# A change to a kernel

A Trainium2 kernel in Tile for eight cores. Each change is traced through the code before it is run; then its result is given, and at the end why.

## The inputs

From the reference program:

~~~python
D_MODEL = 2048
BATCH = 1
SEQ = 256
DEPTH = 1
GLA_HEADS = 4
GLA_DK = D_MODEL // 2 // GLA_HEADS
GLA_DV = D_MODEL // GLA_HEADS
GLA_KEY_WIDTH = GLA_HEADS * GLA_DK
GLA_VAL_WIDTH = GLA_HEADS * GLA_DV
GLA_LOW_RANK = 16
GLA_TAU = 16.0
GLA_CHUNK = 64
GLA_NORM_EPS = 1e-5
LRU_WIDTH = D_MODEL
LRU_BLOCKS = 8
LRU_BLOCK = LRU_WIDTH // LRU_BLOCKS
LRU_C = 8.0
CONV_WIDTH = 4
D_FF = -(-8 * D_MODEL // (3 * 256)) * 256
N_BRANCHES = 2
DEEPNORM_ALPHA = (2 * DEPTH) ** 0.25
DEEPNORM_BETA = (8 * DEPTH) ** -0.25
LN_EPS = 1e-5
SPLIT_SIZES = (GLA_KEY_WIDTH, GLA_KEY_WIDTH, GLA_VAL_WIDTH, GLA_VAL_WIDTH, GLA_LOW_RANK,
               LRU_WIDTH, LRU_WIDTH, N_BRANCHES * D_MODEL)
SPLIT_POINTS = [sum(SPLIT_SIZES[:i + 1]) for i in range(len(SPLIT_SIZES) - 1)]
IN_COLS = sum(SPLIT_SIZES)
kernel_name = "hybrid_gla_rglru_deepnorm"
~~~

The reference program's inputs, by name, type and shape, before any split over the cores:

~~~text
x: bfloat16 [1, 256, 2048]
w_in: bfloat16 [1, 2048, 14352]
gla_w_alpha: bfloat16 [1, 16, 1024]
gla_b_alpha: bfloat16 [1, 1024]
gla_norm_g: bfloat16 [1, 512]
gla_w_o: bfloat16 [1, 2048, 2048]
conv_w: bfloat16 [1, 4, 2048]
conv_b: bfloat16 [1, 2048]
lru_w_a: bfloat16 [1, 8, 256, 256]
lru_b_a: bfloat16 [1, 2048]
lru_w_x: bfloat16 [1, 8, 256, 256]
lru_b_x: bfloat16 [1, 2048]
lru_lambda: bfloat16 [1, 2048]
rnn_w_o: bfloat16 [1, 2048, 2048]
w_out: bfloat16 [1, 2048, 2048]
ln1_g: bfloat16 [1, 2048]
ln1_b: bfloat16 [1, 2048]
w_gate_up: bfloat16 [1, 2048, 11264]
w_down: bfloat16 [1, 5632, 2048]
ln2_g: bfloat16 [1, 2048]
ln2_b: bfloat16 [1, 2048]
~~~

## The kernel

This version passes the check below.

~~~python
from contextlib import ExitStack
import numpy as np
import concourse.bass as bass
from concourse import mybir
from concourse.replica_groups import get_cc_xor_peer_info
BF = mybir.dt.bfloat16
F32 = mybir.dt.float32
AF = mybir.ActivationFunctionType
OP = mybir.AluOpType
ET = mybir.EngineType
ALPHA = 2.0 ** 0.25
M4 = ("core_a", "core_b")
M8 = ("core_a", "core_b", "hbm")
def input_shard_spec():
    return {
        "gla_w_alpha": (None, None, M4),
        "gla_b_alpha": (None, M4),
        "gla_norm_g": (None, "hbm"),
        "gla_w_o": (None, None, M8),
        "conv_w": (None, None, M8),
        "conv_b": (None, M8),
        "lru_w_a": (None, M8, None, None),
        "lru_b_a": (None, M8),
        "lru_w_x": (None, M8, None, None),
        "lru_b_x": (None, M8),
        "lru_lambda": (None, M8),
        "rnn_w_o": (None, None, M8),
        "w_out": (None, M8, None),
        "w_down": (None, M8, None),
    }
def kernel(tc, ins, outs):
    nc = tc.nc
    out = outs[0]
    G8 = [list(range(8))]
    V, S, P, T = nc.vector, nc.scalar, nc.gpsimd, nc.tensor
    es = ExitStack()
    with es:
        p0 = es.enter_context(tc.sbuf_pool(name="p0", bufs=1))
        ps = es.enter_context(tc.psum_pool(name="ps", bufs=1))
        def sb(shape, dt, name):
            return p0.tile(shape, dt, name=name)
        def bank(name, shape=(128, 512), dt=F32, tag="mm", bufs=6):
            return ps.tile(list(shape), dt, name=name, tag=tag, bufs=bufs)
        def small(name, shape, dt=F32):
            return bank(name, shape, dt, tag="sm", bufs=2)
        xT = sb([128, 16, 256], BF, "xT")
        wga = sb([128, 16, 256], BF, "wga")
        wgb = sb([128, 16, 256], BF, "wgb")
        wA = sb([128, 16, 256], BF, "wA")
        wB = sb([128, 16, 256], BF, "wB")
        wO = sb([128, 2, 2048], BF, "wO")
        wguA = sb([128, 8, 1408], BF, "wguA")
        qk2 = sb([128, 2, 2, 256], BF, "qk2")
        zs_ = sb([128, 2, 2048], BF, "zs_")
        sq_all = sb([8, 2, 256], BF, "sq_all")
        A_all = [sb([128, 8, 2, 128], BF, f"A_all{h}") for h in range(2)]
        B_all = [sb([128, 8, 2, 128], BF, f"B_all{h}") for h in range(2)]
        zr = [sb([128, 8, 256], BF, f"zr{h}") for h in range(2)]
        hT_all = [sb([128, 8, 2, 128], BF, f"hT_all{h}") for h in range(2)]
        cst = sb([128, 624], BF, "cst")
        identf = sb([128, 128], F32, "identf")
        onesb = sb([128, 1], BF, "onesb")
        sel = sb([8, 128], BF, "sel")
        avg = sb([128, 128], F32, "avg")
        mask = sb([128, 384], BF, "mask")
        rmask = sb([128, 512], F32, "rmask")
        vrow = sb([20, 128], BF, "vrow")
        vec = sb([128, 20], F32, "vec")
        lnp = sb([128, 4, 256], BF, "lnp")
        xo = sb([128, 2, 256], BF, "xo")
        tha = sb([128, 2, 256], BF, "tha")
        thb = sb([128, 2, 256], BF, "thb")
        epsg = sb([128, 1], F32, "epsg")
        eps4 = sb([128, 1], F32, "eps4")
        tiny = sb([128, 1], F32, "tiny")
        ident = cst[:, 0:128]
        w1 = ExitStack()
        pw = w1.enter_context(tc.sbuf_pool(name="pw", bufs=1))
        def sw(shape, dt, name):
            return pw.tile(shape, dt, name=name)
        wv = sw([128, 16, 256], BF, "wv")
        wlr = sw([128, 16, 16], BF, "wlr")
        wqk = sw([128, 16, 256], BF, "wqk")
        wrx = sw([128, 16, 256], BF, "wrx")
        wry = sw([128, 16, 256], BF, "wry")
        wg = sw([128, 16, 256], BF, "wg")
        wla = sw([128, 2, 256], BF, "wla")
        wlx = sw([128, 2, 256], BF, "wlx")
        walb = sw([33, 256], BF, "walb")
        x1 = ExitStack()
        px = x1.enter_context(tc.sbuf_pool(name="px", bufs=1))
        xs = px.tile([128, 2, 2048], BF, name="xs")
        es.enter_context(tc.manual_schedule(engines={ET.PE, ET.Activation, ET.SP, ET.Pool, ET.DVE}))
        dummy = sb([128, 512], BF, "dummy")
        V.memset(dummy[:], 0.0)
        w_in = ins["w_in"][0]
        x2 = ins["x"][0].rearrange("(t p) d -> p t d", p=128)
        sent = []
        why = mybir.DependencyInfo(mybir.DependencyClass.Sync, mybir.DependencyReason.DATA)
        def big(dst, src, ahead=4):
            d = nc.sync.dma_start(out=dst, in_=src)
            if len(sent) >= ahead:
                tc.add_manual_dep(d.ins, sent[-ahead].ins.name, why, reason="load window")
            sent.append(d)
            return d
        def xload(c):
            big(xs[:, :, c * 512:(c + 1) * 512], x2[:, :, c * 512:(c + 1) * 512], 8)
        import ml_dtypes
        cn = np.zeros((128, 624), np.float32)
        cn[:, 0:128] = np.eye(128)
        cn[:, 128:256] = np.triu(np.ones((128, 128)))
        cn[:, 256:384] = (np.arange(128)[:, None] % 16 == np.arange(128)[None] % 16) / 8.0
        cn[:, 496:512] = np.arange(128)[:, None] % 16 == np.arange(16)[None]
        d_id = nc.inline_tensor(cn[:, 0:128].astype(ml_dtypes.bfloat16), name="c_id")
        d_cn = nc.inline_tensor(cn[:, 128:624].astype(ml_dtypes.bfloat16), name="c_cn")
        nc.scalar.dma_start(out=cst[:, 0:128], in_=d_id[:, :])
        xload(0)
        xload(1)
        S.preload_act_table_set("natural_log_exp_and_others")
        pid = nc.partition_id()
        def wload(dst, off, n, step, k0, k1, c0=0):
            big(dst[:, k0:k1, c0:c0 + n],
                w_in[k0 * 128:k1 * 128, bass.ds(pid * step + off, n)].rearrange("(k p) c -> p k c", p=128))
        selt = np.zeros((8, 8, 128), np.float32)
        for c in range(8):
            selt[c, 2 * (c // 2):2 * (c // 2) + 2, :] = 1.0
        d_sel = nc.inline_tensor(selt.astype(ml_dtypes.bfloat16), name="c_sel")
        rows = {}
        nrow = 0
        def vload(nm, ap, n):
            nonlocal nrow
            rows[nm] = nrow
            P.dma_start(out=vrow[nrow:nrow + n, :], in_=ap)
            nrow += n
        vpid = nc.vector.partition_id()
        q_at = vpid % 2
        k_at = (vpid + 1) % 2
        qk_off = (pid // 2) * 256 + (pid % 2) * 1024
        for c in range(4):
            big(wqk[:, c * 4:c * 4 + 4, :],
                w_in[c * 512:(c + 1) * 512, bass.ds(qk_off, 256)].rearrange("(k p) c -> p k c", p=128), 8)
            if c < 2:
                xload(c + 2)
            if c == 1:
                nc.sync.dma_start(out=wlr[:], in_=w_in[:, 6144:6160].rearrange("(k p) c -> p k c", p=128))
        vload("lam", ins["lru_lambda"].rearrange("o (b p) -> (o b) p", p=128), 2)
        vload("cw", ins["conv_w"][0].rearrange("k (b p) -> (k b) p", p=128), 8)
        vload("cb", ins["conv_b"].rearrange("o (b p) -> (o b) p", p=128), 2)
        vload("ba", ins["lru_b_a"].rearrange("o (b p) -> (o b) p", p=128), 2)
        vload("bx", ins["lru_b_x"].rearrange("o (b p) -> (o b) p", p=128), 2)
        vload("ng", ins["gla_norm_g"].rearrange("o (b p) -> (o b) p", p=128), 2)
        P.dma_start(out=walb[0:16, :], in_=ins["gla_w_alpha"][0])
        P.dma_start(out=walb[16:32, :], in_=ins["gla_w_alpha"][0])
        P.dma_start(out=walb[32:33, :], in_=ins["gla_b_alpha"][:, :])
        P.dma_start(out=cst[:, 128:624], in_=d_cn[:, :])
        P.dma_start(out=sel[:], in_=d_sel[bass.ds(pid, 1), :, :].rearrange("o r c -> (o r) c"))
        for w, off in ((wrx, 6160), (wry, 8208), (wv, 2048), (wg, 4096), (wga, 10256), (wgb, 12304)):
            for k0 in range(0, 16, 4):
                wload(w, off, 256, 256, k0, k0 + 4)
            if w is wry:
                big(wla[:], ins["lru_w_a"][0, 0].rearrange("(k p) c -> p k c", p=128))
                big(wlx[:], ins["lru_w_x"][0, 0].rearrange("(k p) c -> p k c", p=128))
        later = []
        for w, nm in ((wB, "rnn_w_o"), (wA, "gla_w_o")):
            src = ins[nm][0].rearrange("(k p) c -> p k c", p=128)
            for k0 in range(0, 16, 4):
                later.append((w[:, k0:k0 + 4, :], src[:, k0:k0 + 4, :], 4))
        src = ins["w_out"][0].rearrange("(k p) c -> p k c", p=128)
        for n in range(4):
            later.append((wO[:, :, n * 512:(n + 1) * 512], src[:, :, n * 512:(n + 1) * 512], 4))
        small_at = len(later)
        wgu_src = ins["w_gate_up"][0]
        def gupair(dst, k0, d0):
            for k in range(2):
                for c0, off in ((0, 0), (704, 5632)):
                    yield (dst[:, d0 + k, c0:c0 + 704],
                           wgu_src[(k0 + k) * 128:(k0 + k + 1) * 128, bass.ds(pid * 704 + off, 704)], 6)
        for k0 in range(0, 8, 2):
            later += gupair(wguA, k0, k0)
        def pump(n, after=None):
            for dst, src, ahead in later[:n]:
                d = big(dst, src, ahead)
                if after is not None:
                    tc.add_manual_dep(d.ins, after.ins.name, why, reason="after the send's source")
                    after = None
            del later[:n]
        pump(5)
        V.tensor_copy(identf[:], ident)
        V.memset(onesb[:], 1.0)
        V.memset(epsg[:], 1e-5)
        V.memset(eps4[:], 4e-5)
        V.memset(tiny[:], 1.1e-19)
        V.memset(rmask[:], 1.0)
        V.memset(rmask[:, ::64], 0.0)
        V.memset(mask[:, 128:256], 1.0)
        xa = sb([128, 2, 256], F32, "xa")
        with tc.collective(
            replica_groups=G8, sems=25,
            shared_outs=[t[:] for t in (qk2, sq_all, *A_all, *B_all, *zr, *hT_all)],
        ) as cc:
            semi = iter(cc.sems)
            def send(dst, src, **kw):
                sem = next(semi)
                inc = cc.remote_dma_broadcast_einops(dst, src, remote_sem=sem, **kw)
                return lambda: cc.wait_inc(sem, inc, acquire=[dst])
            def xpose(c):
                for i, store in enumerate((V.tensor_copy, S.copy)):
                    k0 = c * 4 + i * 2
                    pt = bank(f"pt{c}{i}", (128, 2, 256), BF)
                    for kk in range(2):
                        for tt in range(2):
                            T.transpose(pt[:, kk, tt * 128:(tt + 1) * 128],
                                        xs[:, tt, (k0 + kk) * 128:(k0 + kk + 1) * 128], ident)
                    store(xT[:, k0:k0 + 2, :], pt[:])
            def proj(w, pb, k0=0, k1=16):
                for k in range(k0, k1):
                    for b in range(2):
                        m = T.matmul(pb[:, b, :], w[:, k, b * 128:(b + 1) * 128], xT[:, k, :],
                                     start=(k == 0 and b == 0), stop=(k == 15), skip_group_check=True)
                return m
            def pbank(name):
                return bank(name, (128, 2, 256))
            warm = bank("warm")
            for _ in range(8):
                T.matmul(warm[:], dummy[:, 0:128], dummy[:], start=True, stop=True)
            xpose(0)
            xpose(1)
            pqk = pbank("pqk")
            proj(wqk, pqk, 0, 4)
            xpose(2)
            proj(wqk, pqk, 4, 8)
            xpose(3)
            plt = small("plt", (128, 2, 16))
            for k in range(16):
                for t in range(2):
                    T.matmul(plt[:, t, :], xT[:, k, t * 128:(t + 1) * 128], wlr[:, k, :],
                             start=(k == 0 and t == 0), stop=(k == 15), skip_group_check=True)
            proj(wqk, pqk, 8, 16)
            v_sb = sw([128, 2, 256], BF, "v_sb")
            lr_sb = sw([128, 2, 2, 16], BF, "lr_sb")
            qkr = sw([128, 2, 256], BF, "qkr")
            S.copy(qkr[:, 0, :], pqk[:, 0, :])
            V.tensor_copy(qkr[:, 1, :], pqk[:, 1, :])
            qk_sem = next(semi)
            incs = set()
            for arm in tc.SwitchCoreId([ET.Pool], n=128):
                peer = get_cc_xor_peer_info(arm.logical, 1)
                cc.remote_dma(qk2[:, 1], qkr[:], remote_sem=qk_sem, pid=peer.peer_pid, routing_id=peer.peer_routing_id,
                              dma_engine_mask=peer.peer_dma_mask)
                incs.add(bin(peer.peer_dma_mask).count("1"))
            (inc,) = incs
            cc.wait_inc(qk_sem, inc, acquire=[qk2[:, 1]])
            x1.close()
            pt_ = w1.enter_context(tc.sbuf_pool(name="ptmp", bufs=1, reuse_waits="tile"))
            def sw(shape, dt, name):
                return pt_.tile(shape, dt, name=name)
            pv = small("pv", (128, 32), BF)
            T.transpose(pv[:, 0:nrow], vrow[0:nrow, :], cst[0:nrow, 0:nrow])
            V.tensor_copy(vec[:, 0:nrow], pv[:, 0:nrow])
            def col(nm, i=0):
                return vec[:, rows[nm] + i:rows[nm] + i + 1]
            def cols(nm, n):
                return vec[:, rows[nm]:rows[nm] + n]
            V.tensor_copy(lr_sb[:, :, 0, :], plt[:])
            V.tensor_sub(lr_sb[:, :, 1, :], plt[:], lr_sb[:, :, 0, :])
            V.tensor_copy(mask[:, 0:128], cst[:, 128:256])
            V.tensor_copy(mask[:, 256:384], cst[:, 128:256])
            V.tensor_copy(avg[:], cst[:, 256:384])
            spr = sw([128, 8, 2], F32, "spr")
            lam = cols("lam", 2)
            S.activation(spr[:, 0, :], lam, AF.Abs)
            S.activation(spr[:, 1, :], spr[:, 0, :], AF.Exp, scale=-1.0)
            V.tensor_scalar(spr[:, 2, :], spr[:, 1, :], 1.0, None, OP.add)
            S.activation(spr[:, 3, :], spr[:, 2, :], AF.Ln)
            prx = pbank("prx")
            proj(wrx, prx, 0, 4)
            lrT = sw([33, 256], BF, "lrT")
            V.memset(lrT[:], 1.0)
            plr = small("plr", (32, 256), BF)
            for t in range(2):
                T.transpose(plr[:, t * 128:(t + 1) * 128], lr_sb[:, t, :, :].rearrange("p a r -> p (a r)"), ident)
            V.tensor_copy(lrT[0:32, :], plr[:])
            V.tensor_scalar(spr[:, 4, :], spr[:, 2, :], -1.0, 1e-30, OP.add, OP.max)
            V.reciprocal(spr[:, 4, :], spr[:, 4, :])
            V.tensor_mul(spr[:, 4, :], spr[:, 4, :], spr[:, 1, :])
            V.tensor_mul(spr[:, 4, :], spr[:, 4, :], spr[:, 3, :])
            V.tensor_scalar(spr[:, 5, :], spr[:, 2, :], 1.0, None, OP.is_equal)
            V.tensor_mul(spr[:, 5, :], spr[:, 5, :], spr[:, 1, :])
            V.tensor_add(spr[:, 4, :], spr[:, 4, :], spr[:, 5, :])
            V.tensor_scalar(spr[:, 5, :], lam, -1.0, 0.0, OP.mult, OP.max)
            V.tensor_add(spr[:, 4, :], spr[:, 4, :], spr[:, 5, :])
            clh = sw([128, 2], F32, "clh")
            nclh = sw([128, 2], F32, "nclh")
            V.tensor_scalar(clh[:], spr[:, 4, :], -4.0, None, OP.mult)
            V.tensor_scalar(nclh[:], spr[:, 4, :], 4.0, None, OP.mult)
            hba = sw([128, 2], F32, "hba")
            hbx = sw([128, 2], F32, "hbx")
            hng = sw([128, 2], F32, "hng")
            V.tensor_scalar(hba[:], cols("ba", 2), 0.5, None, OP.mult)
            V.tensor_scalar(hbx[:], cols("bx", 2), 0.5, None, OP.mult)
            V.tensor_scalar(hng[:], cols("ng", 2), 0.5, None, OP.mult)
            xp = sw([128, 2, 260], F32, "xp")
            T1, T2, T3, T4, T5, T6 = (sw([128, 2, 128], BF, f"T{i}") for i in range(1, 7))
            V.tensor_copy(qk2[:, 0], qkr[:])
            V.memset(xp[:, :, 0:4], 0.0)
            V.memset(T1[:, :, 64:128], 0.0)
            V.memset(T5[:, :, 64:128], 0.0)
            proj(wrx, prx, 4, 8)
            pal = small("pal", (128, 2, 256))
            for b in range(2):
                T.matmul(pal[:, b, :], walb[:, b * 128:(b + 1) * 128], lrT[:], start=(b == 0), stop=True,
                         skip_group_check=True)
            proj(wrx, prx, 8, 16)
            hxf = sw([128, 2, 256], F32, "hxf")
            hx = sw([128, 2, 256], BF, "hx")
            aneg = sw([128, 2, 256], F32, "aneg")
            aabs = sw([128, 2, 256], F32, "aabs")
            cum = aabs
            eb = sw([128, 2, 256], F32, "eb")
            enb = sw([128, 2, 256], F32, "enb")
            E = sw([128, 2, 8], F32, "E")
            S.activation(aabs[:], pal[:], AF.Abs)
            S.activation(aabs[:], aabs[:], AF.Exp, scale=-1.0)
            S.activation(aabs[:], aabs[:], AF.Ln, bias=1.0)
            S.copy(xp[:, :, 4:260], prx[:])
            for b in range(2):
                S.activation(hxf[:, b, :], prx[:, b, :], AF.Identity, bias=col("cb", b), scale=col("cw", 6 + b))
            V.scalar_tensor_tensor(aneg[:], pal[:], 0.0, aabs[:], OP.min, OP.subtract)
            V.tensor_tensor_scan(cum[:].rearrange("p b t -> p (b t)"), rmask[:],
                                 aneg[:].rearrange("p b t -> p (b t)"), 0.0, OP.mult, OP.add)
            for b in range(2):
                for k in range(3):
                    V.scalar_tensor_tensor(hx[:, b, :] if k == 2 else hxf[:, b, :], xp[:, b, 1 + k:257 + k],
                                           col("cw", 2 * k + b), hxf[:, b, :], OP.mult, OP.add)
            S.activation(E[:, :, 0:4], cum[:, :, 63::64], AF.Exp, scale=1.0 / 16)
            S.activation(enb[:], cum[:], AF.Exp, scale=-1.0 / 16)
            S.activation(eb[:], cum[:], AF.Exp, scale=1.0 / 16)
            S.preload_act_table_set("exp_and_others")
            V.tensor_mul(E[:, :, 4:6], E[:, :, 0:2], E[:, :, 1:3])
            V.tensor_mul(E[:, :, 6:7], E[:, :, 4:5], E[:, :, 2:3])
            qd = sw([128, 2, 256], BF, "qd")
            KI = aneg
            V.tensor_mul(KI[:], qk2[:, bass.ds(k_at, 1)].rearrange("p o b t -> p (o b) t"), enb[:])
            V.scalar_tensor_tensor(qd[:], qk2[:, bass.ds(q_at, 1)].rearrange("p o b t -> p (o b) t"),
                                   1.0 / 16, eb[:], OP.mult, OP.mult)
            def ebc(i):
                return E[:, :, i:i + 1].to_broadcast([128, 2, 64])
            S.copy(T1[:, :, 0:64], KI[:, :, 0:64])
            V.tensor_mul(T2[:, :, 0:64], KI[:, :, 0:64], ebc(0))
            S.copy(T2[:, :, 64:128], KI[:, :, 64:128])
            S.copy(T5[:, :, 0:64], KI[:, :, 128:192])
            V.tensor_mul(T6[:, :, 0:64], KI[:, :, 128:192], ebc(2))
            S.copy(T6[:, :, 64:128], KI[:, :, 192:256])
            V.tensor_mul(T3[:, :, 0:64], KI[:, :, 0:64], ebc(4))
            V.tensor_mul(T3[:, :, 64:128], KI[:, :, 64:128], ebc(1))
            V.tensor_mul(T4[:, :, 0:64], KI[:, :, 0:64], ebc(6))
            V.tensor_mul(T4[:, :, 64:128], KI[:, :, 64:128], ebc(5))
            pry = pbank("pry")
            proj(wry, pry)
            ry2 = sw([128, 2, 256], F32, "ry2")
            S.activation(ry2[:], pry[:], AF.Square)
            V.tensor_scalar(ry2[:], ry2[:], 0.044715, 1.0, OP.mult, OP.add)
            V.tensor_mul(ry2[:], ry2[:], pry[:])
            pvl = bank("pvl", (128, 2, 256))
            def vproj(k0, k1):
                for k in range(k0, k1):
                    for t in range(2):
                        T.matmul(pvl[:, t, :], xT[:, k, t * 128:(t + 1) * 128], wv[:, k, :],
                                 start=(k == 0 and t == 0), stop=(k == 15), skip_group_check=True)
            vproj(0, 6)
            pra = pbank("pra")
            pri = pbank("pri")
            for (pg_, wl) in ((pra, wla), (pri, wlx)):
                for j in range(2):
                    for k in range(2):
                        T.matmul(pg_[:, j, :], wl[:, k, j * 128:(j + 1) * 128], hx[:, k, :],
                                 start=(j == 0 and k == 0), stop=(k == 1), skip_group_check=True)
            vproj(6, 16)
            scT = sw([128, 384], BF, "scT")
            psc = small("psc", (128, 384))
            for i, (tt, qc) in enumerate(((T1, 0), (T2, 1), (T5, 2), (T6, 3), (T3, 2), (T4, 3))):
                at = (0, 1, 4, 5, 2, 3)[i]
                for b in range(2):
                    T.matmul(psc[:, at * 64:(at + 1) * 64], tt[:, b, :], qd[:, b, qc * 64:(qc + 1) * 64],
                             start=(i == 0 and b == 0), stop=(b == 1), skip_group_check=True)
            th = eb
            thi = enb
            t2 = aabs
            aa = sw([128, 2, 256], F32, "aa")
            u = aneg
            sg = sw([128, 2, 256], F32, "sg")
            for b in range(2):
                S.activation(th[:, b, :], pra[:, b, :], AF.Tanh, bias=hba[:, b:b + 1], scale=0.5)
            for b in range(2):
                S.activation(aa[:, b, :], th[:, b, :], AF.Exp, bias=clh[:, b:b + 1], scale=clh[:, b:b + 1])
            V.tensor_copy(v_sb[:], pvl[:])
            V.tensor_mul(scT[:], psc[:], mask[:])
            V.tensor_mul(u[:], aa[:], aa[:])
            for b in range(2):
                S.activation(t2[:, b, :], th[:, b, :], AF.Tanh, bias=nclh[:, b:b + 1], scale=nclh[:, b:b + 1])
            V.scalar_tensor_tensor(u[:], u[:], 1.0, t2[:], OP.add, OP.mult)
            for b in range(2):
                S.activation(thi[:, b, :], pri[:, b, :], AF.Tanh, bias=hbx[:, b:b + 1], scale=0.5)
            S.activation(ry2[:], ry2[:], AF.Tanh, scale=0.7978845608028654)
            psO = pbank("psO")
            pg = pbank("pg")
            proj(wg, pg, 0, 4)
            for vb in range(2):
                T.matmul(psO[:, vb, :], v_sb[:, 0, vb * 128:(vb + 1) * 128], scT[:, 0:256],
                         start=(vb == 0), stop=False, skip_group_check=True)
                T.matmul(psO[:, vb, 128:256], v_sb[:, 1, vb * 128:(vb + 1) * 128], scT[:, 256:384],
                         start=False, stop=True, skip_group_check=True)
            osq = sw([128, 2, 256], BF, "osq")
            sq = sw([1, 2, 256], BF, "sq")
            S.activation(osq[:], psO[:], AF.Square)
            S.preload_act_table_set("natural_log_exp_and_others")
            V.scalar_tensor_tensor(thi[:], thi[:], 1.0, hx[:], OP.add, OP.mult)
            proj(wg, pg, 4, 10)
            psq = small("psq", (1, 256))
            for vb in range(2):
                T.matmul(psq[:], onesb[:], osq[:, vb, :], start=(vb == 0), stop=(vb == 1))
            V.tensor_copy(sq[:, 0, :], psq[:])
            last = V.tensor_sub(sq[:, 1, :], psq[:], sq[:, 0, :])
            pump(3, last)
            got_sq = send(sq_all[:], sq[:], repeat="R p a f -> S (R p) a f")
            V.scalar_tensor_tensor(ry2[:], ry2[:], 1.0, pry[:], OP.add, OP.mult)
            S.activation(u[:], u[:], AF.Ln, bias=tiny[:], scale=0.25)
            S.activation(u[:], u[:], AF.Exp, scale=0.5)
            S.preload_act_table_set("exp_and_others")
            V.tensor_mul(u[:], u[:], thi[:])
            hh = eb
            for b in range(2):
                V.tensor_tensor_scan(hh[:, b, :], aa[:, b, :], u[:, b, :], 0.0, OP.mult, OP.add)
            Bt = [sb([128, 2, 128], BF, f"Bt{h}") for h in range(2)]
            for h in range(2):
                hs = slice(h * 128, (h + 1) * 128)
                V.scalar_tensor_tensor(Bt[h][:], ry2[:, :, hs], 0.5, hh[:, :, hs], OP.mult, OP.mult)
            got_B = [send(B_all[0][:], Bt[0][:], repeat="R p b t -> S p R b t")]
            got_sq()
            proj(wg, pg, 10, 16)
            S.activation(sg[:], pg[:], AF.Tanh, scale=0.5)
            V.scalar_tensor_tensor(sg[:], sg[:], 1.0, pg[:], OP.add, OP.mult)
            for b in range(2):
                V.scalar_tensor_tensor(sg[:, b, :], sg[:, b, :], hng[:, b:b + 1], psO[:, b, :], OP.mult, OP.mult)
            S.preload_act_table_set("natural_log_exp_and_others")
            def gate(w, th_, h, k0=0, k1=16, pb=None):
                hs = slice(h * 128, (h + 1) * 128)
                pb = pb or bank(f"pgate{h}", (128, 2, 128))
                for k in range(k0, k1):
                    for b in range(2):
                        T.matmul(pb[:, b, :], w[:, k, b * 128:(b + 1) * 128], xT[:, k, hs],
                                 start=(k == 0 and b == 0), stop=(k == 15), skip_group_check=True)
                def tanh():
                    return S.activation(th_[:, :, hs], pb[:], AF.Tanh, scale=0.5)
                return tanh
            rst = sw([128, 1, 256], F32, "rst")
            At = [sb([128, 2, 128], BF, f"At{h}") for h in range(2)]
            tanh_a = gate(wga, tha, 0)
            psR = small("psR", (128, 256))
            for i in range(2):
                T.matmul(psR[:], sel[:], sq_all[:, i, :], start=(i == 0), stop=(i == 1))
            tanh_b = gate(wgb, thb, 0)
            S.activation(rst[:, 0, :], psR[:], AF.Ln, bias=epsg[:], scale=1.0 / 512)
            S.activation(rst[:, 0, :], rst[:, 0, :], AF.Exp, scale=-0.5)
            S.preload_act_table_set("exp_and_others")
            tanh_a()
            last = tanh_b()
            for h in range(2):
                hs = slice(h * 128, (h + 1) * 128)
                V.tensor_mul(At[h][:], sg[:, :, hs], rst[:, :, hs].to_broadcast([128, 2, 128]))
            for h in range(2):
                src = ins["x"][0, bass.ds(pid * 16 + h * 128, 16), :].rearrange("t (c f) -> c t f", c=8)
                d = nc.sync.dma_start(out=xo[:, h, :], in_=src)
                tc.add_manual_dep(d.ins, last.ins.name, why, reason="after the send's source")
            pump(4)
            def lnload(i, nm):
                nc.sync.dma_start(out=lnp[:, i, :], in_=ins[nm].rearrange(
                    "o (c f) -> c o f", c=8).to_broadcast([8, 16, 256]))
            lnload(0, "ln1_g")
            lnload(1, "ln1_b")
            pump(3)
            got_A = [send(A_all[0][:], At[0][:], repeat="R p b t -> S p R b t")]
            got_B[0]()
            got_A[0]()
            w1.close()
            p2 = es.enter_context(tc.sbuf_pool(name="p2", bufs=1, reuse_waits="tile"))
            wguB = p2.tile([128, 8, 1408], BF, name="wguB")
            wd = p2.tile([128, 5, 2048], BF, name="wd")
            wdr = p2.tile([128, 2048], BF, name="wdr")
            for k0 in range(8, 16, 2):
                later += gupair(wguB, k0, k0 - 8)
            wd_src = ins["w_down"][0]
            for n in range(4):
                ns = slice(n * 512, (n + 1) * 512)
                later.append((wd[:, 0:3, ns], wd_src[64:448, ns].rearrange("(b p) c -> p b c", p=128), 6))
                later.append((wd[:, 3:5, ns], wd_src[448:704, ns].rearrange("(b p) c -> p b c", p=128), 6))
                later.append((wdr[64:128, ns], wd_src[0:64, ns], 6))
            def pt2(shape, dt, name):
                return p2.tile(shape, dt, name=name)
            mt = pt2([128, 2, 256], F32, "mt")
            mb = pt2([128, 2, 256], F32, "mb")
            mer = [pt2([128, 2, 128], BF, f"mer{h}") for h in range(2)]
            zs = [zs_[:, h, :] for h in range(2)]
            res = [pt2([128, 256], F32, f"res{h}") for h in range(2)]
            def ymm(w, src, h, nm, mid, done):
                hs = slice(h * 128, (h + 1) * 128)
                for b in range(2):
                    pb = bank(f"{nm}{h}{b}", (128, 128))
                    for k in range(16):
                        T.matmul(pb[:], w[:, k, b * 128:(b + 1) * 128], src[h][:, k // 2, k % 2, :],
                                 start=(k == 0), stop=(k == 15))
                        if mid and (b, k) in mid:
                            mid[b, k]()
                    done(pb, b, hs)
            def yb(h, mid=None):
                def done(pb, b, hs):
                    V.scalar_tensor_tensor(mb[:, b, hs], thb[:, b, hs], 1.0, pb[:], OP.add, OP.mult)
                ymm(wB, B_all, h, "pyb", mid, done)
            def ya(h, mid=None):
                def done(pb, b, hs):
                    V.scalar_tensor_tensor(mt[:, b, hs], tha[:, b, hs], 1.0, pb[:], OP.add, OP.mult)
                    V.tensor_add(mer[h][:, b, :], mt[:, b, hs], mb[:, b, hs])
                ymm(wA, A_all, h, "pya", mid, done)
            def evac(n, dst, src):
                if n % 2:
                    return S.copy(dst, src)
                return V.tensor_copy(dst, src)
            def wout(h, each=None):
                pz = {}
                def mm(n, b):
                    if b == 0:
                        pz[n] = bank(f"pz{h}{n}")
                    T.matmul(pz[n][:], mer[h][:, b, :], wO[:, b, n * 512:(n + 1) * 512],
                             start=(b == 0), stop=(b == 1))
                def store(n):
                    last = evac(n, zs[h][:, n * 512:(n + 1) * 512], pz[n][:])
                    if each:
                        each(n)
                    return last
                for n in range(3):
                    mm(n, 0)
                for n in range(3):
                    mm(n, 1)
                    store(n)
                hv = [bank(f"pz{h}3{i}", (128, 256)) for i in range(2)]
                for i in range(2):
                    cs = slice(1536 + i * 256, 1792 + i * 256)
                    for b in range(2):
                        T.matmul(hv[i][:], mer[h][:, b, :], wO[:, b, cs], start=(b == 0), stop=(b == 1))
                    last = S.copy(zs[h][:, cs], hv[i][:])
                if each:
                    each(3)
                return last
            def a2a(h):
                return send(zr[h][:], zs[h], rearrange="R (S t) (c f) -> S (c t) R f", sizes={"c": 8})
            def colbase(base, nm):
                pz = small("pc" + nm, (128, 256))
                T.matmul(pz[:], identf[:], base, start=True, stop=False)
                return pz
            def colsum(h, pz=None, c0=0, c1=8):
                own = pz is None
                if own:
                    pz = small(f"pcs{h}", (128, 256))
                for c in range(c0, c1):
                    T.matmul(pz[:], cst[:, 496 - 16 * c:624 - 16 * c], zr[h][:, c, :],
                             start=(own and c == 0), stop=(c == 7))
                return pz
            def added(pz, base, nm):
                z = pt2([128, 256], F32, "z" + nm)
                V.scalar_tensor_tensor(z[:], pz[:], 1.0, base, OP.mult, OP.add)
                return z
            class Norm:
                def __init__(self, z, i, eps, nm):
                    self.z, self.i, self.eps, self.nm = z, i, eps, nm
                    bs = pt2([128, 6], F32, "bs" + nm)
                    self.mv = pt2([128, 2], F32, "mv" + nm)
                    V.bn_stats(bs[:], z)
                    V.bn_aggr(self.mv[:], bs[:])
                    V.scalar_tensor_tensor(self.mv[:, 1:2], self.mv[:, 0:1], self.mv[:, 0:1], self.mv[:, 1:2],
                                           OP.mult, OP.add)
                def stat(self):
                    self.pst = small("ps" + self.nm, (128, 2))
                    T.matmul(self.pst[:], avg[:], self.mv[:], start=True, stop=True)
                def scale(self, dst):
                    ms = pt2([128, 2], F32, "ms" + self.nm)
                    t1 = pt2([128, 256], F32, "t1" + self.nm)
                    mu = self.pst[:, 0:1]
                    V.tensor_scalar(ms[:, 0:1], mu, mu, self.pst[:, 1:2], OP.mult, OP.subtract)
                    S.activation(ms[:, 1:2], ms[:, 0:1], AF.Ln, bias=self.eps[:], scale=-1.0)
                    S.activation(ms[:, 1:2], ms[:, 1:2], AF.Exp, scale=-0.5)
                    V.scalar_tensor_tensor(t1[:], self.z, mu, lnp[:, 2 * self.i, :], OP.subtract, OP.mult)
                    V.scalar_tensor_tensor(dst, t1[:], ms[:, 1:2], lnp[:, 2 * self.i + 1, :], OP.mult, OP.add)
                    self.t1, self.rs = t1, ms[:, 1:2]
            hb = [pt2([128, 256], BF, f"hb{h}") for h in range(2)]
            hT = [pt2([128, 2, 128], BF, f"hT{h}") for h in range(2)]
            def hsend(h, nrm):
                pT = small(f"pT{h}", (128, 2, 128), BF)
                for b in range(2):
                    T.transpose(pT[:, b, :], hb[h][:, b * 128:(b + 1) * 128], ident)
                copied = V.tensor_copy(hT[h][:], pT[:])
                return send(hT_all[h][:], hT[h][:], repeat="R p b q -> S p R b q"), copied
            def residual(h, nrm):
                V.scalar_tensor_tensor(res[h][:], nrm.t1[:], nrm.rs, lnp[:, 1, :], OP.mult, OP.add)
                V.tensor_scalar(res[h][:], res[h][:], ALPHA, None, OP.mult)
            class Pieces:
                def __init__(self, h):
                    self.h, self.sems, self.incs = h, (next(semi), next(semi)), ([], [])
                def send(self, n, w=2):
                    h, i, c = self.h, n // 3, int(2 * n)
                    self.incs[int(i)].append(cc.remote_dma_broadcast_einops(
                        zr[h][:, c:c + w, :], zs[h][:, c * 256:(c + w) * 256], remote_sem=self.sems[int(i)],
                        rearrange="R (S t) (c f) -> S (R t) c f", sizes={"c": w}))
                def got(self):
                    for i, (c0, c1) in enumerate(((0, 6), (6, 8))):
                        cc.wait_inc(self.sems[i], sum(self.incs[i]), acquire=[zr[self.h][:, c0:c1, :]])
            gate(wga, tha, 1)()
            yb(0)
            ya(0)
            pieces = Pieces(0)
            wout(0, pieces.send)
            pieces.got()
            for every, mine in ((B_all[1], Bt[1]), (A_all[1], At[1])):
                send(every[:], mine[:], repeat="R p b t -> S p R b t")()
            V.tensor_scalar(xa[:], xo[:], 2.0 * ALPHA, None, OP.mult)
            pgb = bank("pgb1", (128, 2, 128))
            gate(wgb, thb, 1, 0, 12, pgb)
            pz = colsum(0, None, 0, 6)
            z0 = added(colsum(0, pz, 6), xa[:, 0, :], "z0")
            last = gate(wgb, thb, 1, 12, 16, pgb)()
            S.preload_act_table_set("natural_log_exp_and_others")
            pump(6, last)
            n0 = Norm(z0[:], 0, eps4, "a0")
            sent_h = []
            yb(1, {(1, 0): lambda: (n0.stat(), n0.scale(hb[0][:]))})
            ya(1, {(0, 11): lambda: sent_h.append(hsend(0, n0))})
            got_h0, last = sent_h[0]
            pump(2, last)
            pieces = Pieces(1)
            last = wout(1, pieces.send)
            pump(10, last)
            got_h0()
            pieces.got()
            residual(0, n0)
            sgl = [pt2([128, 5, 128], BF, f"sgl{h}") for h in range(2)]
            act = [pt2([128, 5, 128], BF, f"act{h}") for h in range(2)]
            rem = [pt2([128, 128], BF, f"rem{h}") for h in range(2)]
            for h in range(2):
                V.memset(rem[h][0:64, :], 0.0)
            V.memset(wdr[0:64, :], 0.0)
            sgr = [pt2([128, 128], BF, f"sgr{h}") for h in range(2)]
            class GateUp:
                def __init__(self, h):
                    self.h = h
                    b0, b1, b2 = (bank(f"gu{i}{h}", (128, 4, 128)) for i in range(3))
                    self.b = b0, b1, b2
                    self.dsts = [b0[:, j, :] for j in range(4)] + [b1[:, 0, :], b1[:, 1, :]]
                    self.dsts += [b2[:, j, :] for j in range(4)] + [b1[:, 2, :]]
                def run(self, k0, k1, js=range(11)):
                    for k in range(k0, k1):
                        wk = (wguA if k < 8 else wguB)[:, k % 8, :]
                        c, b = k // 2, k % 2
                        rhs = hT_all[self.h][:, :, b, c * 16:(c + 1) * 16]
                        for j in js:
                            T.matmul(self.dsts[j], wk[:, j * 128:(j + 1) * 128], rhs,
                                     start=(k == 0 and j in (0, 4, 6)), stop=(k == 15), skip_group_check=True)
                def gate0(self):
                    h, (b0, b1, b2) = self.h, self.b
                    S.activation(sgr[h][64:128, :], b0[0:64, 0, :], AF.Silu)
                    V.tensor_mul(rem[h][64:128, :], sgr[h][64:128, :], b1[64:128, 1, :])
                    S.activation(sgl[h][0:64, 0:4, :], b0[64:128, :, :], AF.Silu)
                    S.activation(sgl[h][64:128, 0:3, :], b0[0:64, 1:4, :], AF.Silu)
                def gate1(self):
                    h, (b0, b1, b2) = self.h, self.b
                    S.activation(sgl[h][64:128, 3:5, :], b1[0:64, 0:2, :], AF.Silu)
                    S.activation(sgl[h][0:64, 4, :], b1[64:128, 0, :], AF.Silu)
                    V.tensor_mul(act[h][:, 4, :], sgl[h][:, 4, :], b1[:, 2, :])
                def up(self, j0, j1):
                    h = self.h
                    V.tensor_mul(act[h][:, j0:j1, :], sgl[h][:, j0:j1, :], self.b[2][:, j0:j1, :])
            g0, g1 = GateUp(0), GateUp(1)
            g0.run(0, 2)
            g0.run(2, 3, range(4))
            pz = colsum(1, None, 0, 6)
            z1 = added(colsum(1, pz, 6), xa[:, 1, :], "z1")
            n1 = Norm(z1[:], 0, eps4, "a1")
            g0.run(2, 3, range(4, 11))
            g0.run(3, 5)
            n1.stat()
            n1.scale(hb[1][:])
            g0.run(5, 7)
            got_h1, last = hsend(1, n1)
            pump(99, last)
            lnload(2, "ln2_g")
            lnload(3, "ln2_b")
            got_h1()
            S.preload_act_table_set("silu_and_others")
            g0.run(7, 10)
            g0.run(10, 11, range(5))
            residual(1, n1)
            g1.run(0, 10)
            g0.run(10, 11, range(5, 11))
            g0.run(11, 16, (4, 5, 10))
            g0.gate1()
            g0.run(11, 16, range(4))
            g0.gate0()
            g0.run(11, 16, (6, 7, 8, 9))
            g0.up(0, 4)
            g1.run(10, 11)
            pds = [t[:].rearrange("p a b -> p (a b)") for t in g0.b]
            def lead(h, n, cs=slice(0, 512), i=None):
                pd = pds[(h * 4 + n) % 3 if i is None else i][:, 0:cs.stop - cs.start]
                ns = slice(n * 512 + cs.start, n * 512 + cs.stop)
                T.matmul(pd, act[h][:, 4, :], wd[:, 4, ns], start=True, stop=False)
                T.matmul(pd, rem[h][:], wdr[:, ns], start=False, stop=False)
                return h, pd, ns
            def rest(part, store, mid=None):
                h, pd, ns = part
                for b in range(4):
                    T.matmul(pd, act[h][:, b, :], wd[:, b, ns], start=False, stop=(b == 3))
                    if mid and b == 2:
                        mid()
                return store(zs[h][:, ns], pd)
            yt = [pt2([128, 256], BF, f"yt{h}") for h in range(2)]
            yds = [hT_all[h][:].rearrange("p r b t -> p r (b t)") for h in range(2)]
            def ysend(h, n):
                w = 8 // n
                return [send(yds[h][:, g * w:(g + 1) * w, :], yt[h][g * w * 16:(g + 1) * w * 16, :],
                             repeat="R (c t) f -> S (R t) c f", sizes={"c": w}) for g in range(n)]
            def store(h, gots, engines, after=None):
                w = 8 // len(gots)
                for g, got in enumerate(gots):
                    got()
                    d = engines[g].dma_start(
                        out=out[0, h * 128:(h + 1) * 128, g * w * 256:(g + 1) * w * 256].rearrange(
                            "t (c f) -> t c f", c=w), in_=yds[h][:, g * w:(g + 1) * w, :])
                    if after is not None:
                        tc.add_manual_dep(d.ins, after.ins.name, why, reason="after the last partials")
            d_sem = next(semi)
            d_incs = []
            leads = [lead(0, 0), lead(0, 1)]
            for n in range(4):
                rest(leads[n] if n < 2 else lead(0, n), S.copy if n % 2 else V.tensor_copy)
                d_incs.append(cc.remote_dma_broadcast_einops(
                    zr[0][n * 32:(n + 1) * 32], zs[0][:, n * 512:(n + 1) * 512], remote_sem=d_sem,
                    rearrange="R (S t) (c f) -> S (c t) R f", sizes={"c": 2}))
            cc.wait_inc(d_sem, sum(d_incs), acquire=[zr[0][:]])
            z0 = pt2([128, 256], F32, "zd0")
            def total(i):
                cs = slice(i * 128, (i + 1) * 128)
                V.tensor_reduce(z0[:, cs], zr[0][:, :, cs].rearrange("p r f -> p f r"), mybir.AxisListType.X, OP.add)
            g1.run(11, 16, (4, 5, 10))
            g1.gate1()
            total(0)
            g1.run(11, 16, range(4))
            g1.gate0()
            S.preload_act_table_set("natural_log_exp_and_others")
            g1.run(11, 16, (6, 7, 8, 9))
            g1.up(0, 2)
            g1.up(2, 4)
            total(1)
            V.tensor_add(z0[:], z0[:], res[0][:])
            n0 = Norm(z0[:], 1, epsg, "b0")
            pieces = Pieces(1)
            leads = [lead(1, 0), lead(1, 1)]
            rest(leads[0], S.copy)
            pieces.send(0)
            rest(leads[1], S.copy)
            pieces.send(1)
            rest(lead(1, 2), S.copy, n0.stat)
            n0.scale(yt[0][:])
            pieces.send(2)
            rest(lead(1, 3, slice(0, 256), 1), S.copy)
            pieces.send(3, 1)
            rest(lead(1, 3, slice(256, 384), 2), S.copy)
            last = rest(lead(1, 3, slice(384, 512), 0), S.copy)
            pieces.send(3.5, 1)
            gots = ysend(0, 2)
            pieces.got()
            store(0, gots, (nc.sync, nc.sync), last)
            pc1 = colbase(res[1][:], "d1")
            colsum(1, pc1, 0, 6)
            colsum(1, pc1, 6)
            n1 = Norm(pc1[:], 1, epsg, "b1")
            n1.stat()
            n1.scale(yt[1][:])
            store(1, ysend(1, 4), (nc.sync, nc.sync, nc.scalar, nc.sync))
~~~

## The check

Each version is built for the chip and then run in the instruction-level simulator with its race detector on. The run must end, and the outputs must be finite and agree with the reference within bounds. A version can fail by a data race, a semaphore race, a deadlock, NaN or inf, wrong values, a read of memory that it has not written, or a refusal by the build. The simulator fills memory that was never written with NaN and refuses most reads of bytes that still belong to an earlier tile. Tile gives a tile its slot at its first write; tiles of one tag take their slots in the order in which the code first writes them, while other ready work may be reordered; a deadlock over slots is found when the kernel is built.

## Change 1, to the kernel above

~~~diff
--- before.py
+++ after.py
@@ -585,9 +585,9 @@
                     ms = pt2([128, 2], F32, "ms" + self.nm)
                     t1 = pt2([128, 256], F32, "t1" + self.nm)
                     mu = self.pst[:, 0:1]
-                    V.tensor_scalar(ms[:, 0:1], mu, mu, self.pst[:, 1:2], OP.mult, OP.subtract)
-                    S.activation(ms[:, 1:2], ms[:, 0:1], AF.Ln, bias=self.eps[:], scale=-1.0)
-                    S.activation(ms[:, 1:2], ms[:, 1:2], AF.Exp, scale=-0.5)
+                    V.tensor_scalar(self.mv[:, 0:1], mu, mu, None, OP.mult)
+                    V.tensor_sub(ms[:, 0:1], self.pst[:, 1:2], self.mv[:, 0:1])
+                    P.tensor_scalar(ms[:, 1:2], ms[:, 0:1], self.eps, -0.5, OP.add, OP.pow)
                     V.scalar_tensor_tensor(t1[:], self.z, mu, lnp[:, 2 * self.i, :], OP.subtract, OP.mult)
                     V.scalar_tensor_tensor(dst, t1[:], ms[:, 1:2], lnp[:, 2 * self.i + 1, :], OP.mult, OP.add)
                     self.t1, self.rs = t1, ms[:, 1:2]
@@ -629,7 +629,7 @@
             last = gate(wgb, thb, 1, 12, 16, pgb)()
             S.preload_act_table_set("natural_log_exp_and_others")
             pump(6, last)
-            n0 = Norm(z0[:], 0, eps4, "a0")
+            n0 = Norm(z0[:], 0, 4e-5, "a0")
             sent_h = []
             yb(1, {(1, 0): lambda: (n0.stat(), n0.scale(hb[0][:]))})
             ya(1, {(0, 11): lambda: sent_h.append(hsend(0, n0))})
@@ -682,7 +682,7 @@
             g0.run(2, 3, range(4))
             pz = colsum(1, None, 0, 6)
             z1 = added(colsum(1, pz, 6), xa[:, 1, :], "z1")
-            n1 = Norm(z1[:], 0, eps4, "a1")
+            n1 = Norm(z1[:], 0, 4e-5, "a1")
             g0.run(2, 3, range(4, 11))
             g0.run(3, 5)
             n1.stat()
@@ -759,7 +759,7 @@
             g1.up(2, 4)
             total(1)
             V.tensor_add(z0[:], z0[:], res[0][:])
-            n0 = Norm(z0[:], 1, epsg, "b0")
+            n0 = Norm(z0[:], 1, 1e-5, "b0")
             pieces = Pieces(1)
             leads = [lead(1, 0), lead(1, 1)]
             rest(leads[0], S.copy)
@@ -780,7 +780,7 @@
             pc1 = colbase(res[1][:], "d1")
             colsum(1, pc1, 0, 6)
             colsum(1, pc1, 6)
-            n1 = Norm(pc1[:], 1, epsg, "b1")
+            n1 = Norm(pc1[:], 1, 1e-5, "b1")
             n1.stat()
             n1.scale(yt[1][:])
             store(1, ysend(1, 4), (nc.sync, nc.sync, nc.scalar, nc.sync))
~~~

### Trace

1. Hunks in order.
 - Hunk 1, `Norm.scale`: the fused `mu*mu - E2` becomes a VectorE square written into `self.mv[:, 0:1]`, a VectorE subtract into `ms[:, 0:1]`, and a GpSimd `(ms0 + eps) ** -0.5` into `ms[:, 1:2]`. Two ScalarE activations go.
 - Hunks 2 to 5: the `eps` argument of the four `Norm` objects turns from the tiles `eps4`/`epsg` into the floats 4e-5 and 1e-5. No shape, tag, semaphore or bank index changes.

2. Arithmetic. Before, `ms[:,0:1] = mu*mu - E2`, which is minus the variance. Then Ln took `-1.0*ms + eps`, and Exp took `-0.5` of that, giving (var+eps)^-0.5. Now `mv0 = mu*mu`. Next, `V.tensor_sub(ms[:, 0:1], self.pst[:, 1:2], self.mv[:, 0:1])` gives E2 - mu*mu = var, with the sign flipped as needed. Then `(var + eps)` to the power -0.5 is the same number. The constants match the memsets: `V.memset(eps4[:], 4e-5)` and `V.memset(epsg[:], 1e-5)`, and objects a0 and a1 get 4e-5 while b0 and b1 get 1e-5. The cancellation in E2 - mu*mu was there before, in fp32. All the new tiles are F32, so no low-precision step enters.

3. Could pow get a base at or below zero and yield NaN? The rows are layer-norm inputs over 2048 values. Rounding error in the variance is a few units in 1e-7 of E2, and the variance of such a row is of the order of E2 itself. The base is positive, and the former Ln needed the same positivity.

4. Does the square destroy a value that is still wanted? `self.mv` is filled by `bn_aggr` and then `V.scalar_tensor_tensor(self.mv[:, 1:2], ...)`. It is read by `T.matmul(self.pst[:], avg[:], self.mv[:], ...)` in `stat`. Every use calls `stat` first:
 - a0: the lambda `(n0.stat(), n0.scale(hb[0][:]))`;
 - a1: `n1.stat()` then `n1.scale(hb[1][:])`;
 - b0: `rest(lead(1, 2), S.copy, n0.stat)`, where `mid` runs at b == 2, then `n0.scale(yt[0][:])`;
 - b1: `n1.stat()` then `n1.scale(yt[1][:])`.
 After `scale` nobody reads `mv`; `residual` uses `nrm.t1` and `nrm.rs` only. The write after the TensorE read is ordered twice over: Tile tracks it as a write-after-read, and the square itself reads `pst`, which that matmul produced.

5. Operand rules. `V.tensor_scalar(self.mv[:, 0:1], mu, mu, None, OP.mult)` has one PSUM tensor input plus a PSUM pointer scalar. The Trainium skill's PSUM page limits VectorE to one PSUM tensor input and says pointer scalars do not count. The form with `None` as second scalar already occurs in `V.tensor_scalar(hba[:], cols("ba", 2), 0.5, None, OP.mult)`, so the arguments line up. `V.tensor_sub` takes one PSUM tensor and one SBUF tensor, both starting at partition 0; it has no second PSUM input.

6. The GpSimd instruction. The same page says GpSimd cannot touch PSUM. `P.tensor_scalar(ms[:, 1:2], ms[:, 0:1], self.eps, -0.5, OP.add, OP.pow)` has input and output in `ms`, made by `pt2([128, 2], F32, ...)`, which is the SBUF pool `p2`. Both scalars are fp32 immediates, because hunks 2 to 5 convert all four callers. Had one caller kept a tile, `self.eps` without `[:]` would be a bare tile; a count of the `Norm(` sites gives a0, a1, b0, b1, and all are changed. Whether `OP.pow` is accepted on GpSimd the Trainium skill does not say; the operation is elementwise on 128 lanes, and no printed line speaks against it. This remains a residual doubt about the build.

7. Cross-engine order on `ms`. VectorE writes column 0, GpSimd reads it and writes column 1, and VectorE reads column 1 in `V.scalar_tensor_tensor(dst, t1[:], ms[:, 1:2], ...)`. Those are read-after-write pairs on a Tile tile, so semaphores are generated. The VectorE to VectorE pair on `mv[:, 0:1]` is a same-engine read-after-write of a [128,1] value, the kind the VectorE page calls unsafe without a wait. Tile tracks that dependency on the tile as well. `residual` reads `nrm.rs`, column 1, later, under the same tracking.

8. Queue order on Pool under `manual_schedule`, which lists `ET.Pool`. Could the new instruction block a send that its own input needs? For a0 its input is `z0` from `colsum(0)`, which needs the `Pieces(0)` arrivals; those sends were issued earlier, in `wout(0, pieces.send)`. The next Pool work after it is `hsend(0, n0)`, which depends on `hb[0]` and so on the pow. For b0, `n0.scale` stands between `pieces.send(1)` and `pieces.send(2)`. Its input is `zr[0]`, acquired through `cc.wait_inc(d_sem, ...)`, and the four sends for it precede. `pieces.send(2)` merely follows in the queue and is delayed. For a1, inputs come from `Pieces(1)`, already sent in `wout(1, ...)`; for b1, likewise after `pieces.send(3.5, 1)`. Every wait points to earlier program order, on every core alike, so no cycle forms.

9. Reuse of the remotely written buffers. Does removing ScalarE steps drop a wait that protected `zr` or `hT_all`? The removed Ln/Exp sat between `ms` and `dst`; the chain `zr` → `z` → `t1` → `dst` → send is still a data chain. `zr[0]` is overwritten by d-phase sends only after `got_h0`, whose data comes from each peer's `hb[0]`, produced after that peer's `colsum(0)`. `yt[0]` still waits on `total(1)`. No removed wait guarded these.

10. Slots. `ms` now gets its first write from `tensor_sub`, still before `t1`, in one `bufs=1` pool with unique names, so nothing rotates. The `sm` bank of `pst` keeps its last reader, the `t1` instruction with `mu`. Space is unchanged.

11. Activation tables. `S.preload_act_table_set("natural_log_exp_and_others")` remains in front of a0 and before b0 with only copies to follow; copy is in every set by the ScalarE page. Silu keeps its own preload. `eps4` is now written and never read, which is not a fault by any printed rule.

12. Weighing. The values agree term by term, all reads follow writes that Tile orders, and the Pool queue has no cycle. The riskiest new access is the GpSimd read and write of `ms`; the SBUF declaration `ms = pt2([128, 2], F32, ...)` and the tracked dependency close it. What remains is whether the build takes pow on that engine. The forecast is a pass.

Verdict before the run: it passes the check (chance of passing: 85 in 100).

### Result

The version was refused by the build.

~~~text
AssertionError: tensor_scalar on nc.gpsimd: op0=add and op1=pow must each be one of bypass, add, subtract, mult, max, min, is_equal, is_gt, is_ge, is_le, is_lt, the Pool engine's TENSOR_SCALAR op set (neuron-cc: NCC_IXCG966 "Instruction engine check failed (Pool)"; a bit-vector op pair is a Vector-engine-only form there, NCC_IBIR766). not_equal and the bit-vector ops run on nc.vector.tensor_scalar; divide, pow, mod and abs_max on neither engine's tensor_scalar
~~~

## Why change 1 failed

Another version passed the same check. Against the failing version (the hunks that bear on the fault; 7 others are left out):

~~~diff
--- before.py
+++ after.py
@@ -585,9 +585,9 @@
                     ms = pt2([128, 2], F32, "ms" + self.nm)
                     t1 = pt2([128, 256], F32, "t1" + self.nm)
                     mu = self.pst[:, 0:1]
-                    V.tensor_scalar(self.mv[:, 0:1], mu, mu, None, OP.mult)
-                    V.tensor_sub(ms[:, 0:1], self.pst[:, 1:2], self.mv[:, 0:1])
-                    P.tensor_scalar(ms[:, 1:2], ms[:, 0:1], self.eps, -0.5, OP.add, OP.pow)
+                    V.tensor_scalar(ms[:, 0:1], mu, mu, self.pst[:, 1:2], OP.mult, OP.subtract)
+                    S.activation(ms[:, 1:2], ms[:, 0:1], AF.Ln, bias=self.eps[:], scale=-1.0)
+                    S.activation(ms[:, 1:2], ms[:, 1:2], AF.Exp, scale=-0.5)
                     V.scalar_tensor_tensor(t1[:], self.z, mu, lnp[:, 2 * self.i, :], OP.subtract, OP.mult)
                     V.scalar_tensor_tensor(dst, t1[:], ms[:, 1:2], lnp[:, 2 * self.i + 1, :], OP.mult, OP.add)
                     self.t1, self.rs = t1, ms[:, 1:2]
@@ -629,13 +633,13 @@
             last = gate(wgb, thb, 1, 12, 16, pgb)()
             S.preload_act_table_set("natural_log_exp_and_others")
             pump(6, last)
-            n0 = Norm(z0[:], 0, 4e-5, "a0")
+            n0 = Norm(z0[:], 0, eps4, "a0")
             sent_h = []
             yb(1, {(1, 0): lambda: (n0.stat(), n0.scale(hb[0][:]))})
             ya(1, {(0, 11): lambda: sent_h.append(hsend(0, n0))})
             got_h0, last = sent_h[0]
             pump(2, last)
-            pieces = Pieces(1)
+            pieces = Pieces(1, (6, 8))
             last = wout(1, pieces.send)
             pump(10, last)
             got_h0()
@@ -682,7 +686,7 @@
             g0.run(2, 3, range(4))
             pz = colsum(1, None, 0, 6)
             z1 = added(colsum(1, pz, 6), xa[:, 1, :], "z1")
-            n1 = Norm(z1[:], 0, 4e-5, "a1")
+            n1 = Norm(z1[:], 0, eps4, "a1")
             g0.run(2, 3, range(4, 11))
             g0.run(3, 5)
             n1.stat()
@@ -759,8 +767,8 @@
             g1.up(2, 4)
             total(1)
             V.tensor_add(z0[:], z0[:], res[0][:])
-            n0 = Norm(z0[:], 1, 1e-5, "b0")
-            pieces = Pieces(1)
+            n0 = Norm(z0[:], 1, epsg, "b0")
+            pieces = Pieces(1, (6, 7, 8))
             leads = [lead(1, 0), lead(1, 1)]
             rest(leads[0], S.copy)
             pieces.send(0)
@@ -774,13 +782,14 @@
             rest(lead(1, 3, slice(256, 384), 2), S.copy)
             last = rest(lead(1, 3, slice(384, 512), 0), S.copy)
             pieces.send(3.5, 1)
-            gots = ysend(0, 2)
+            gots = ysend(0, (4, 4))
             pieces.got()
             store(0, gots, (nc.sync, nc.sync), last)
-            pc1 = colbase(res[1][:], "d1")
+            pc1 = colbase("d1")
             colsum(1, pc1, 0, 6)
-            colsum(1, pc1, 6)
-            n1 = Norm(pc1[:], 1, 1e-5, "b1")
+            colsum(1, pc1, 6, 7)
+            colsum(1, pc1, 7)
+            n1 = Norm(pc1[:], 1, epsg, "b1")
             n1.stat()
             n1.scale(yt[1][:])
-            store(1, ysend(1, 4), (nc.sync, nc.sync, nc.scalar, nc.sync))
+            store(1, ysend(1, (1, 2, 2, 2, 1)), (nc.sync, nc.scalar, nc.sync, nc.scalar, nc.sync))
~~~

The deciding line is `P.tensor_scalar(ms[:, 1:2], ms[:, 0:1], self.eps, -0.5, OP.add, OP.pow)`. The assertion reports `op0=add and op1=pow` on `nc.gpsimd`. Each op must be in the Pool engine's TENSOR_SCALAR set: bypass, add, subtract, mult, max, min and five comparisons. `OP.add` is in that set and `OP.pow` is not. The message adds that pow is on neither engine's tensor_scalar. This rule comes from the message.

The builder stops when it emits the instruction. `Norm.scale` is called four times (a0, a1, b0, b1). The message does not name the call; likely it is a0, whose `scale` the code reaches first, inside `yb(1, ...)`. Space, ordering and values play no part.

The passing version removes all three new lines of `scale` and restores `AF.Ln` with `scale=-1.0` and `bias=self.eps[:]`, then `AF.Exp` with `scale=-0.5`, on ScalarE. The four callers hand over the tiles `eps4` and `epsg` again, which `self.eps[:]` requires. That cures the refusal, because no pow is left.

On a chip. The build refuses this version, so no program exists and nothing reaches a chip.

The trace in hindsight. Step 6 went wrong. It picked the right instruction, then wrote "Whether `OP.pow` is accepted on GpSimd the Trainium skill does not say" and "no printed line speaks against it", and step 12 turned that open question into a pass. Legality was assumed from the shape of the operation. The printed kernel gave a warning: it uses `OP.pow` nowhere, every `tensor_scalar` op in it is add, mult, max, subtract or `is_equal`, and both of its reciprocal square roots, in `rst` and in `scale`, go through Ln and Exp on ScalarE. No compute instruction in it is issued as `P.` either. So the new line had no precedent in engine or in op.

Step 9 is loose: `got_h0()` executes nothing. What orders the d-phase sends is that `g0.run` reads `hT_all[0]`, which waits for the count, and `zs[0]` is computed from that result. The arithmetic of step 2 and the four call sites of steps 4 and 6 recount correctly.

To carry over. When a change moves work into a `tensor_scalar` on GpSimd, check each ALU op against the Pool engine's permitted set; `OP.pow` is refused there, and the message says VectorE's `tensor_scalar` does not take it either.
